# A change to a kernel

A Trainium2 kernel in raw Bass. Each change is traced through the code before it is run; then its result is given, and at the end why.

## The inputs

From the reference program:

~~~python
D_MODEL = 1024
BATCH = 1
SEQ = 256
DEPTH = 2
CHUNK = 64
Q_BLOCK = 128
PLE_DIM = 256
D_FF = 2816
CONV_DIM = 512
CONV_GROUPS = 8
CONV_K = 3
N_HEADS = 8
NOPE_DIM = 128
ROPE_DIM = 64
V_DIM = 128
Q_LORA = 384
KV_LORA = 256
ROPE_THETA = 10000.0
EPS = 1e-6
QK_DIM = NOPE_DIM + ROPE_DIM
ATTN_SCALE = QK_DIM ** -0.5
IN_SPLITS = (CONV_DIM, CONV_DIM, CONV_DIM, Q_LORA, KV_LORA, ROPE_DIM, D_MODEL, D_MODEL)
IN_COLS = sum(IN_SPLITS)
GLA_HEADS = 4
GLA_DK = D_MODEL // 2 // GLA_HEADS
GLA_DV = D_MODEL // GLA_HEADS
GLA_GATE_RANK = 16
GLA_TAU = 16.0
GLA_CHUNK = 64
NSA_HEADS = 16
NSA_GROUPS = 4
NSA_HPG = NSA_HEADS // NSA_GROUPS
NSA_HEAD_DIM = D_MODEL // NSA_HEADS
CMP_BLOCK = 32
CMP_STRIDE = 16
CMP_HIDDEN = 256
SLC_BLOCK = 64
SLC_TOP_N = 16
WINDOW = 512
ROPE_THETA_2 = 500000.0
ROT_DIM = NSA_HEAD_DIM // 4
N_EXPERTS = 16
N_EXPERT_GROUPS = 4
EXPERTS_PER_GROUP = N_EXPERTS // N_EXPERT_GROUPS
TOP_K = 2
D_FF_EXPERT = D_MODEL // 4
DN_ALPHA = (2 * DEPTH) ** 0.25
def setup_inputs(seed=0):
    out = dict(first_inputs(seed))
    for name, value in second_inputs(seed + 1).items():
        if name != "x":
            out[name + "_2"] = value
    return out
def setup_inputs(seed=0):
    import zlib
    import numpy as np
    out = dict(_drawn_inputs(seed))
    spreads = {}
    factors = {'nsa_cmp_pe_2': 2.721}
    for name, (base, spread) in spreads.items():
        noise = np.random.default_rng([zlib.crc32(name.encode()), seed]).standard_normal(out[name].shape)
        drawn = base * np.exp(spread * noise) if base else spread * noise
        out[name] = __import__('jax').numpy.asarray(drawn.astype(out[name].dtype))
    for name, factor in factors.items():
        out[name] = (out[name] * factor).astype(out[name].dtype)
    return out
~~~

## The kernel

This version passes the check below. Parts that the changes do not touch are left out, as marked.

~~~python
import math
from contextlib import ExitStack, contextmanager
import numpy as np
import concourse.bass as bass
from concourse import mybir
F32 = mybir.dt.float32
F32R = mybir.dt.float32r
BF16 = mybir.dt.bfloat16
I32 = mybir.dt.int32
ALU = mybir.AluOpType
ACT = mybir.ActivationFunctionType
AX = mybir.AxisListType
P = 128
T = 256
TT = T // P
D = 1024
KD = D // P
DEPTH = 2
# ... lines 19 to 24 left out
EPS, LN_EPS = 1e-6, 1e-5
GH, GDK, GDV, GRANK, GTAU = 4, 128, 256, 16, 16.0
NHEADS, NG, HPG, DH = 16, 4, 4, 64
NCMP = 15
CSTR = 16
CHID = 256
CROWS = NCMP * NG + 2
NE, EG = 16, 4
ALPHA = (2 * DEPTH) ** 0.25
# ... lines 34 to 37 left out
SIDE = 256
FF_TRIPS = DFF // SIDE
BLOCKS = EG + 1
TILES = BLOCKS * EG
MOE_UNITS = 3 * NE
NSA_UNITS = 22
# ... lines 44 to 49 left out
HALVES = [(0, 4), (4, 8)]
PIECES = [(0, 2), (2, 4), (4, 6), (6, 8)]
# ... lines 52 to 58 stand in the diff
SMALL = dict(layers=DEPTH * LAYER_COLS, final=8, b_gate=4, gla_g=2, ln_g=32, ln_b=32, w_low=128, w_up=512,
             w_router=128, b_router=16, w_gates=384, w2k=256, w2v=128, pe=32)
def moe_raws(first):
# ... lines 62 to 77 left out
LAYER_AT, _ = offsets(LAYER_SMALL)
# ... lines 79 to 84 left out
def constants():
    c = np.zeros((P, CONST_COLS), np.float32)
    def put(name, a):
        o, n = CONST_AT[name]
        c[:, o:o + n] = np.asarray(a, np.float32).reshape(a.shape[0], n)
# ... lines 90 to 95 stand in the diff
        for i in range(8):
            rot[h + 8 + i, h + i] = -1.0
# ... lines 98 to 115 left out
    seen = end[None, None, :] <= pos[:, :, None]
# ... lines 117 to 124 left out
    put("tile_base", np.broadcast_to(P * groups[None], (P, TT * EG)))
    put("tile_over", np.broadcast_to((EG - 1) * P - P * groups[None], (P, TT * EG)))
# ... lines 127 to 146 left out
    units = []
# ... lines 148 to 154 left out
        half = ROPE // 2
# ... lines 156 to 178 left out
    q, k, v, _, r = np.split(w, np.cumsum([nk, nk, nv, GRANK]), axis=1)
# ... lines 180 to 183 left out
    q, kc, vc, ks, vs, kw, vw, _ = np.split(w, np.cumsum([NHEADS * DH] + [n] * 6), axis=1)
# ... lines 185 to 198 left out
    def put(name, v):
        o, n = SMALL_AT[name]
        s[:v.shape[0], o:o + n] = v.reshape(v.shape[0], n)
# ... lines 202 to 214 left out
    lo = 2 * GH * GDK + GH * GDV
# ... lines 216 to 229 left out
    def more(self, sem, n=1, tag=""):
        key = sem.name + tag
        self.count[key] = self.count.get(key, 0) + n
        return self.at(sem, tag)
    def at(self, sem, tag=""):
# ... lines 235 to 243 left out
        before = dict(self.count)
# ... lines 245 to 252 left out
def two_blocks(nc, per_trip, stream, consts, masks, smalls, x_in, p_in, pos_in, out):
    n_units = stream.shape[0]
    with ExitStack() as ctx:
        def sb(name, shape, dt=F32):
            return ctx.enter_context(nc.sbuf_tensor(name, shape, dt))
        def sem(name):
            return ctx.enter_context(nc.semaphore(name))
# ... lines 260 to 263 left out
        x32 = sb("x32", [P, KD, T])
        x_hi = sb("x_hi", [P, KD, T], F32R)
        x_lo = sb("x_lo", [P, KD, T], F32R)
# ... lines 267 to 277 left out
        stats = sb("stats", [P, 64])
# ... lines 279 to 281 left out
        y_hi = nc.alloc_sbuf_tensor_at("y_hi", [P, KD, T], F32R, offset=y_at)
        y_lo = nc.alloc_sbuf_tensor_at("y_lo", [P, KD, T], F32R, offset=y_at + 4 * KD * T)
        raw_y = nc.alloc_sbuf_tensor_at("raw_y", [P, 2, UNIT], F32, offset=y_at)
        slots_x = nc.alloc_sbuf_tensor_at("slots_x", [P, BLOCKS, 2, KD, P], F32R, offset=arena_at)
        psa = ctx.enter_context(nc.psum_tensor("psa", [P, 4, 512], F32))
        psd = ctx.enter_context(nc.psum_tensor("psd", [P, 4, 512], F32))
        raws = [raw[:, s, :] for s in range(SLOTS)] + [x32[:].rearrange("p k t -> p (k t)")]
        raws += [raw_y[:, s, :] for s in range(2)]
        def psa_of(bank):
            return psa[:, bank, :]
        def psd_of(bank):
            return psd[:, bank, :]
# ... lines 294 to 301 left out
        def const(name):
            o, n = CONST_AT[name]
            return cst[:, o:o + n]
        def small(name):
            o, n = SMALL_AT[name]
            return sml[:, o:o + n]
# ... lines 308 to 310 left out
        ident, ones = const("ident"), const("ones")
# ... lines 312 to 351 left out
        gla_r = view(10240, KD, T)
# ... lines 353 to 356 left out
        sq8 = view(12288, KD, T)
# ... lines 358 to 366 left out
        logits_t = view(12288, T)
# ... lines 368 to 370 left out
        one_hot_t = x_flat[1][:, 0:BLOCKS * T].rearrange("p (b t) -> p b t", b=BLOCKS)
        hid_h, hid_l = (x_flat[i][:, 1536:2048].rearrange("p (n k s) -> p n k s", n=2, k=2) for i in range(2))
        token_h, token_l = (t[:].rearrange("p k t -> p (k t)").rearrange("p (a d) -> p a d", a=TT)
                            for t in (y_hi, y_lo))
# ... lines 375 to 380 stand in the diff
        nsa_v = view(6144, 2, TT, NG, 192)
# ... lines 382 to 384 left out
        nsa_vc = view(14336, NG, 2, P)
# ... lines 386 to 388 left out
        nsa_pt = view(11264, NG, T)
# ... lines 390 to 404 left out
        unit_done = sem("unit_done")
# ... lines 406 to 412 left out
        norm_in = sem("norm_in")
        low_in = sem("low_in")
        bank_done = sem("bank_done")
# ... lines 416 to 423 stand in the diff
        x_ready = sem("x_ready")
# ... lines 425 to 439 left out
        pe_out = sem("pe_out")
# ... lines 441 to 447 stand in the diff
        group_won, ranked, slots_known = sem("group_won"), sem("ranked"), sem("slots_known")
# ... lines 449 to 451 left out
        one_hot_turned, one_hot_copied = sem("one_hot_turned"), sem("one_hot_copied")
# ... lines 453 to 463 stand in the diff
        def _(sp):
            seen = Seen("sp", per_trip)
            n = DEPTH * LAYER_COLS
            for dst, src in ((sml[:, 0:n], smalls[:, 0:n]), (h[:], x_in)):
                sp.dma_start(dst, src).then_inc(stream_in, 16)
            ring = [0]
            def fetch(at):
                s = ring[0] % SLOTS
                ring[0] += 1
                for c, landed in zip(UNIT_HALVES, (raw_full[s], raw_rest[s])):
                    sp.wait_ge(lo_done, seen.more(lo_done))
                    sp.dma_start(raw[:, s, c], stream[at, :, c]).then_inc(landed, 16)
            def experts(at):
                order = moe_raws(ring[0] % SLOTS)
                fetched = seen.at(lo_done)
                for u, (n, part) in enumerate(MOE_ORDER):
                    r = order[u]
                    earlier = [v for v in range(u) if order[v] == r]
                    if n == NE and part == 0:
                        sp.wait_ge(group_known, seen.more(group_known))
                        group = sp.value_load(which_group[0:1, :], min_val=0, max_val=EG - 1)
                    if earlier:
                        sp.wait_ge(lo_done, 2 * (SLOTS + earlier[-1] + 1) + fetched)
# ... lines 487 to 493 stand in the diff
                    if u < SLOTS:
                        for c, landed in zip(UNIT_HALVES, (raw_full[r], raw_rest[r])):
                            sp.dma_start(raws[r][:, c], stream[source, :, c]).then_inc(landed, 16)
                    else:
                        sp.dma_start(raws[r], stream[source]).then_inc(raw_full[r], 16)
                ring[0] += len(MOE_ORDER)
                seen.more(lo_done, 2 * len(MOE_ORDER))
            dense = n_units - 2 * MOE_UNITS - NSA_UNITS
# ... lines 502 to 504 left out
            for j in range(dense // SLOTS * SLOTS, dense):
                fetch(j)
# ... lines 507 to 516 stand in the diff
            pool.wait_ge(stream_in, 32)
# ... lines 518 to 523 left out
            pool.tensor_copy(ident_bf[:], ident).then_inc(pool_ready, 1)
# ... lines 525 to 534 left out
        def _(act):
# ... lines 536 to 538 left out
            def step(ins):
                ins.then_inc(act_step, 1)
                act.wait_ge(act_step, seen.more(act_step))
            moe_ring = []
            def split_hi():
                s = ring[0] % SLOTS
                ring[0] += 1
                if moe_ring:
                    r = moe_ring.pop(0)
                    act.wait_ge(raw_full[r], seen.more(raw_full[r], 16))
                    act.wait_ge(unit_done, seen.more(unit_done, tag="slot"))
                    act.activation(w_hi[:, s, :], raws[r], ACT.Copy).then_inc(hi_done, 2)
                    return
                act.wait_ge(raw_full[s], seen.more(raw_full[s], 16))
                act.wait_ge(unit_done, seen.more(unit_done, tag="slot"))
                act.activation(w_hi[:, s, UNIT_HALVES[0]], raw[:, s, UNIT_HALVES[0]], ACT.Copy).then_inc(hi_done, 1)
                act.wait_ge(raw_rest[s], seen.more(raw_rest[s], 16))
                act.activation(w_hi[:, s, UNIT_HALVES[1]], raw[:, s, UNIT_HALVES[1]], ACT.Copy).then_inc(hi_done, 1)
            def split_x(pieces, src, hi, to=0):
                for a, b in pieces:
                    act.wait_ge(x32_ready, seen.more(x32_ready))
                    act.activation(hi[:, to + a:to + b, :], src[:, a:b, :], ACT.Copy).then_inc(xh_ready, 1)
# ... lines 561 to 575 left out
            def squares(src=h, n=KD, to=x32):
                act.activation(to[:, 0:n, :], src[:, 0:n, :], ACT.Square).then_inc(sq_ready, 1)
            def logs_and_powers():
                act.preload_act_table_set("natural_log_exp_and_others")
            def inverse_root(mean_square, features=D, eps=EPS):
                logs_and_powers()
# ... lines 582 to 611 stand in the diff
                    done = seen.more(unit_done, tag="result")
                    if after is not None:
                        act.wait_ge(unit_done, done)
                        after(j)
# ... lines 616 to 636 left out
            def moe(last):
# ... lines 638 to 655 left out
                def hidden_hi(n):
                    act.wait_ge(moe_turned, seen.more(moe_turned))
                    act.activation(hid_h[:, n % 2], psa[:, 2 + n % 2, 0:SIDE].rearrange("p (k s) -> p k s", k=2),
                                   ACT.Copy).then_inc(moe_hid_hi, 1)
                def out_hi(b):
                    for half in range(2):
                        if half == 0:
                            act.wait_ge(moe_out, seen.more(moe_out))
                        else:
                            act.wait_ge(unit_done, seen.more(unit_done, 1 if b < EG else 2, "result"))
                        act.activation(y_h[:, b, 512 * half:512 * half + 512], psd[:, 2 * (b % 2) + half, :],
                                       ACT.Copy).then_inc(moe_out_hi, 1)
# ... lines 668 to 674 stand in the diff
                tokens_hi(1)
# ... lines 676 to 789 left out
            act.activation(gla_kend, gla_t, ACT.Exp, scale=1.0 / GTAU).then_inc(act_out, 1)
            units(4)
            units(4, activate_to(gla_r, ACT.Silu))
            for i in range(GH):
                act.wait_ge(pe_to_act, seen.more(pe_to_act))
                act.activation(sq8[:, 2 * i:2 * i + 2, :], pair(i), ACT.Square).then_inc(head_squared, 1)
            logs_and_powers()
            act.wait_ge(stat_done, seen.more(stat_done))
            step(act.activation(gla_rs, psd[:, 0:2, :].rearrange("p a (b t) -> p (a b) t", b=2), ACT.Ln,
                                bias=LN_EPS, scale=1.0 / GDV))
# ... lines 800 to 808 stand in the diff
                for i0 in (0, 8):
                    act.activation(by_block(y_hi, a)[:, i0:i0 + 8, 0:60].rearrange("p i (c g) -> p i c g", g=NG),
                                   block_tokens(a, i0), ACT.Copy)
                act.activation(by_block(y_hi, a)[:, :, 60:62], pe_both, ACT.Copy).then_inc(xh_ready, 1)
# ... lines 813 to 820 left out
            act.activation(nsa_p, nsa_s, ACT.Exp, scale=DH ** -0.5).then_inc(act_out, 1)
            units(2)
            act.wait_ge(pe_to_act, seen.more(pe_to_act))
# ... lines 824 to 832 stand in the diff
            seen.more(unit_done, SLOTS, "result")
            ring = [0]
            def step(ins):
                ins.then_inc(dve_step, 1)
                dve.wait_ge(dve_step, seen.more(dve_step))
            def mark(signal):
                dve.drain().then_inc(signal, 1)
            def settle():
                dve.drain()
            moe_ring = []
            def split_lo():
                s = ring[0] % SLOTS
                ring[0] += 1
                if moe_ring:
                    r = moe_ring.pop(0)
                    dve.wait_ge(hi_done, seen.more(hi_done, 2))
                    dve.tensor_tensor(w_lo[:, s, :], raws[r], w_hi[:, s, :], ALU.subtract).then_inc(lo_done, 2)
                    return
                for c in UNIT_HALVES:
                    dve.wait_ge(hi_done, seen.more(hi_done))
                    dve.tensor_tensor(w_lo[:, s, c], raw[:, s, c], w_hi[:, s, c], ALU.subtract).then_inc(lo_done, 1)
            def split_x(pieces, src, hi, lo, to=0):
                for a, b in pieces:
                    dve.wait_ge(xh_ready, seen.more(xh_ready))
                    dve.tensor_tensor(lo[:, to + a:to + b, :], src[:, a:b, :], hi[:, to + a:to + b, :],
                                      ALU.subtract).then_inc(x_ready, 1)
            def operand_lo(j, gains, to):
                dve.wait_ge(xh_ready, seen.more(xh_ready))
                hi, lo = to
# ... lines 862 to 864 left out
                ins.then_inc(x_ready, 1)
            def fold_squares():
                dve.wait_ge(sq_ready, seen.more(sq_ready))
                step(dve.tensor_tensor(x32[:, 0:4, :], x32[:, 0:4, :], x32[:, 4:8, :], ALU.add))
                dve.tensor_tensor(x32[:, 0:2, :], x32[:, 0:2, :], x32[:, 2:4, :], ALU.add).then_inc(folded, 1)
            def wait_rstd():
# ... lines 871 to 904 stand in the diff
                    if not late_split:
                        split_lo()
                    done = seen.more(unit_done, tag="result")
                    if after is not None:
                        settle()
                        dve.wait_ge(unit_done, done)
                        ins = after(j)
                        if ins is not None:
                            ins.then_inc(evac, 1)
                    if late_split:
                        split_lo()
# ... lines 916 to 1095 left out
                def residual(j):
                    hj = h[:, 2 * j:2 * j + 2, :]
                    dve.tensor_tensor(hj, hj, pair(j), ALU.add).then_inc(norm_in, 1)
                    if j > 0:
                        operand_lo(j - 1, gain("ffn2"), (y_hi, y_lo))
# ... lines 1101 to 1202 left out
                ins.then_inc(for_pe, 1)
            units(2, None)
# ... lines 1205 to 1211 stand in the diff
                for k in range(*piece):
                    ins = dve.scalar_tensor_tensor(x32[:, k, :], x32[:, k, :], small("gla_g")[:, k % 2:k % 2 + 1],
                                                   gla_rs[:, i, :], ALU.mult, ALU.mult)
                ins.then_inc(x32_ready, 1)
# ... lines 1216 to 1227 stand in the diff
                    v = v.unsqueeze(3) if mine else v.unsqueeze(2)
                    return v.broadcast_to([P, n_x, EG, EG])
                full = slice(0, n_x * EG * EG)
# ... lines 1231 to 1240 left out
            def moe(last):
# ... lines 1242 to 1289 left out
                step(dve.scalar_tensor_tensor(r_over, rank, float(P), const("tile_over"), ALU.is_ge, ALU.mult))
                step(dve.tensor_tensor(r_slot, rank, const("tile_base"), ALU.add))
# ... lines 1292 to 1298 left out
                step(dve.scalar_tensor_tensor(r_big, psa[:, 1, TT * EG:TT * EG + EG], float(P), const("group"),
                                              ALU.is_gt, ALU.mult))
# ... lines 1301 to 1314 left out
                for n in range(TILES):
# ... lines 1316 to 1324 left out
                    if more or not last:
                        split_lo()
                    hidden_lo(n)
                    if more:
# ... lines 1329 to 1341 stand in the diff
                    dst = nsa_c32[:, kind, 2 * j:2 * j + 2, :]
                    dve.tensor_copy(dst[0:DH, :, :], pair(2 * kind + j)[0:DH])
                    return dve.tensor_copy(dst[DH:P, :, 0:T - 1], pair(2 * kind + j)[DH:P, :, 1:T])
# ... lines 1345 to 1453 left out
            dve.wait_ge(unit_done, seen.more(unit_done, tag="result"))
# ... lines 1455 to 1458 left out
            def branch_gate(t):
                head, branch = t // 2, t % 2
# ... lines 1461 to 1470 stand in the diff
            seen.more(lo_done, 2 * SLOTS)
            ring = [0]
            pending = []
            def take():
                s = ring[0] % SLOTS
                ring[0] += 1
                pe.wait_ge(lo_done, seen.more(lo_done, 2))
                return s
            def settle(leave=0):
                while len(pending) > leave:
                    signal = pending.pop(0)
                    pe.wait_ge(signal, seen.more(signal))
            def product(out, w, x, first, last, weights_move=False):
                (wh, wl), (xh, xl) = w, x
                for n, (a, b) in enumerate(((wh, xh), (wh, xl), (wl, xh))):
                    lhs, rhs = (b, a) if weights_move else (a, b)
                    ins = pe.matmul(out, lhs, rhs, start=first and n == 0, stop=last and n == 2,
                                    skip_group_check=True)
                return ins
            def parts(s, a, b):
                return w_hi[:, s, a:b], w_lo[:, s, a:b]
# ... lines 1492 to 1505 left out
            def dense(n, nk, blocks, operand, signal=evac, first_wait=(), k0=0, bank=0,
                      acc=psa):
                banks = max(1, blocks // 2)
                for j in range(n):
                    settle(4 // banks - 1)
                    b0 = 2 * ((bank + j * banks) % 4)
                    columns([block_of(b0 + i, acc) for i in range(blocks)], nk, operand, k0,
                            first_wait if j == 0 else ())
                    if signal is not None:
                        pending.append(signal)
            def stat(out, src, n=KD, signal=stat_done, wait=None, every=KD):
                for k in range(n):
                    if wait is not None and k % every == 0:
                        pe.wait_ge(wait, seen.more(wait))
                    ins = pe.matmul(out, ones, src[:, k, :], start=k == 0, stop=k == n - 1)
                if signal is not None:
                    ins.then_inc(signal, 1)
# ... lines 1523 to 1534 stand in the diff
                def down(last):
# ... lines 1536 to 1560 left out
                keep_warm(6, psa_of(2))
# ... lines 1562 to 1584 stand in the diff
                pe.matmul(psa[:, 1, 0:n], tri, r_win, start=True, stop=False, skip_group_check=True)
                pe.matmul(psa[:, 1, EG:EG + n], ones, r_win[:, 0:EG].unsqueeze(1).broadcast_to([P, 2, EG]),
                          start=False, stop=False, skip_group_check=True)
                pe.matmul(psa[:, 1, n:n + EG], ones, r_win[:, EG:n], start=False, stop=True,
                          skip_group_check=True).then_inc(ranked, 1)
# ... lines 1590 to 1613 left out
                def down(n):
# ... lines 1615 to 1619 left out
                    for half in range(2):
# ... lines 1621 to 1624 left out
                                          j == EG - 1 and k == 1, True)
# ... lines 1626 to 1637 stand in the diff
                pe.wait_ge(slots_lo, seen.more(slots_lo, 4))
                gate_up(0, 1)
                pe.wait_ge(gates_ready, seen.more(gates_ready))
                for b in range(BLOCKS):
                    for tt in range(TT):
                        ins = pe.matmul(psd[:, 3, b * NE:b * NE + NE], one_hot_f[:, tt, b * P:b * P + P],
                                        r_tmp[:, tt * NE:tt * NE + NE], start=b == 0 and tt == 0, stop=tt == 1,
                                        skip_group_check=True)
# ... lines 1646 to 1652 left out
                for k in range(KD):
                    for tt in range(TT):
                        for i in range(2):
                            ins = pe.matmul(psa[:, 2 + k // 4, (k % 4) * P:(k % 4) * P + P],
                                            token[i][:, tt, k * P:k * P + P], one_hot[:, tt, EG * P:BLOCKS * P],
                                            start=k % 4 == 0 and tt == 0 and i == 0, stop=tt == 1 and i == 1,
                                            skip_group_check=True)
                    if k in (3, 7):
                        ins.then_inc(gathered, 1)
                for n in range(1, TILES):
# ... lines 1663 to 1665 left out
                    turn(n - 1)
# ... lines 1667 to 1685 stand in the diff
                              skip_group_check=True)
# ... lines 1687 to 1698 left out
                def weigh(t):
                    pe.wait_ge(pt_ready, seen.more(pt_ready))
                    first, last = t % per_out == 0, t % per_out == per_out - 1
# ... lines 1702 to 1710 left out
                    pe.matmul(out, v0, probs_t[t % 2][:, 0:T], start=first and not opened, stop=False,
                              skip_group_check=True)
                    ins = pe.matmul(out[:, P:T], v1, probs_t[t % 2][:, T:384], start=False, stop=last,
                                    skip_group_check=True)
                    if last:
                        ins.then_inc(pv_done, 1)
                for t in range(items + 3):
                    if t < items:
                        score(t)
                    if t == 2:
                        settle()
                    if 0 <= t - 2 < items:
# ... lines 1723 to 1728 stand in the diff
            seen.more(norm_in, 4)
            seen.more(sq_ready)
            with seen.loop(pe, "layers", DEPTH):
                feed_forward("ffn1", FF_TRIPS)
                for j, n in enumerate((2, 1, 2, 2)):
                    dense(1, KD, n, x, first_wait=STARTS if j == 0 else (), bank=j)
                    if j == 0:
                        stat(psd[:, 3, 0:T], x32, 2, wait=folded)
# ... lines 1737 to 1847 left out
            for i in range(GH):
                for dv in range(2):
                    v0 = i * GDV + dv * P
                    for tt in range(TT):
                        pe.matmul(psa[:, i, dv * T + tt * P:dv * T + tt * P + P], gla_v[:, tt, v0:v0 + P],
                                  gla_scores[:, 2 * i + tt, :], start=dv == 0 and tt == 0, stop=False,
                                  skip_group_check=True)
# ... lines 1855 to 1860 left out
            for i in range(GH):
                pe.wait_ge(head_squared, i + 1)
                for k in range(2):
# ... lines 1864 to 1874 stand in the diff
                ins.then_inc(pe_out, 1)
            dense(4 + 2, KD, 2, x, first_wait=STARTS)
# ... lines 1877 to 1956 left out
            def nsa_values(t):
                head, branch = t // 2, t % 2
# ... lines 1959 to 1969 stand in the diff
    a = {name: np.asarray(v) for name, v in inputs.items()}
# ... lines 1971 to 1994 left out
~~~

## The check

Each version is built for the chip and then run in the instruction-level simulator with its race detector on. The run must end, and the outputs must be finite and agree with the reference within bounds. A version can fail by a data race, a semaphore race, a deadlock, NaN or inf, wrong values, a read of memory that it has not written, or a refusal by the build. The simulator fills memory that was never written with NaN and refuses most reads of bytes that still belong to an earlier tile.

## Change 1, to the kernel above

~~~diff
--- before.py
+++ after.py
@@ -52,7 +52,7 @@
 STARTS = (0, 2, 4, 6)
 CONSTS = dict(ident=128, ones=128, same_chunk=128, rot=128, cosk=256, sink=256,
               cosc=60, sinc=60, cmask=64, any_key=2, inv_freq=1, lower=16,
-              earlier=128, tile_base=8, tile_over=8, group=4)
+              earlier=128, tile_base=8, tile_over=8, group=4, alpha_ident=128)
 MASK_COLS = 2 * 3 * P
 LAYER_SMALL = dict(ffn1=8, mix=8, qn=3, kvn=2, conv=12, ffn2=8, ple=8)
 LAYER_COLS = sum(LAYER_SMALL.values())
@@ -90,6 +90,7 @@
     p = np.arange(P)
     put("ident", np.eye(P))
     put("ones", np.ones((P, P)))
+    put("alpha_ident", ALPHA * np.eye(P))
     put("same_chunk", (p[:, None] // CHUNK == p[None] // CHUNK) & (p[:, None] <= p[None]))
     rot = np.zeros((P, P))
     for h in range(0, P, DH):
@@ -375,6 +376,12 @@
         y_h = slots_x[:, :, 0].rearrange("p b k s -> p b (k s)")
         y_l = slots_x[:, :, 1].rearrange("p b k s -> p b (k s)")
         scatter_banks = [psd_of(2), psd_of(3), psa_of(0), psa_of(2)]
+        n_tok = x32[:].rearrange("p k t -> p (k t)").rearrange("p (a d) -> p a d", a=TT)
+        parts_bn = stats[:, 0:48].rearrange("p (a j s) -> p a j s", a=TT, s=6)
+        tok_mv = stats[:, 48:52].rearrange("p (a s) -> p a s", s=2)
+        tok_rstd, tok_shift = stats[:, 52:54], stats[:, 54:56]
+        turn_psd = [psd_of(b) for b in range(4)]
+        turn_rest = [psd_of(0), psd_of(1), psa_of(1), psa_of(3)]
         nsa_q = view(0, KD, T)
         nsa_ks = view(2048, NG, 2, T)
         nsa_kw = view(4096, NG, 2, T)
@@ -416,8 +423,6 @@
         sq_ready = sem("sq_ready")
         folded = sem("folded")
         stat_done = sem("stat_done")
-        mean_done = sem("mean_done")
-        xm_ready = sem("xm_ready")
         rstd_ready = sem("rstd_ready")
         x32_ready = sem("x32_ready")
         xh_ready = sem("xh_ready")
@@ -441,7 +446,14 @@
         pe_to_act = sem("pe_to_act")
         dve_step = sem("dve_step")
         act_step = sem("act_step")
-        normed = sem("normed")
+        heads_read = sem("heads_read")
+        z_done = sem("z_done")
+        moments_known = sem("moments_known")
+        tok_rstd_ready = sem("tok_rstd_ready")
+        shift_ready = sem("shift_ready")
+        first_normal, second_normal = sem("first_normal"), sem("second_normal")
+        turned = sem("turned")
+        even_normed, odd_normed = sem("even_normed"), sem("odd_normed")
         token_out, token_hi = sem("token_out"), sem("token_hi")
         logits_out, logits_copied, logits_turned = sem("logits_out"), sem("logits_copied"), sem("logits_turned")
         scores_ready = sem("scores_ready")
@@ -453,11 +465,16 @@
         moe_silu, moe_hid, moe_turned = sem("moe_silu"), sem("moe_hid"), sem("moe_turned")
         moe_hid_hi, moe_hid_lo = sem("moe_hid_hi"), sem("moe_hid_lo")
         moe_out, moe_out_hi, moe_out_lo = sem("moe_out"), sem("moe_out_hi"), sem("moe_out_lo")
-        result_ready = sem("result_ready")
         stored = sem("stored")
         block = ctx.enter_context(nc.Block())
         def pair(bank):
             return psa[:, bank, :].rearrange("p (a t) -> p a t", a=2)
+        def projected(tt, half):
+            return psa[:, 2 * half:2 * half + 2, tt * T:tt * T + T]
+        def scattered(tt, half):
+            return scatter_banks[2 * half + tt].rearrange("p (a t) -> p a t", a=2)
+        def normal(tt, half):
+            return n_tok[:, tt, 512 * half:512 * half + 512].rearrange("p (a t) -> p a t", a=2)
         def four(half, acc=psa):
             return acc[:, 2 * half:2 * half + 2, :].rearrange("p a (b t) -> p (a b) t", b=2)
         @block.sync
@@ -487,7 +504,7 @@
                     elif r < SLOTS:
                         sp.wait_ge(lo_done, 2 * (u + 1) + fetched)
                     elif r == RAW_X:
-                        sp.wait_ge(normed, seen.more(normed, 4))
+                        sp.wait_ge(turned, seen.more(turned, 4))
                     elif r == RAW_Y:
                         sp.wait_ge(gathered, seen.more(gathered, KD + 2))
                     source = at + 3 * n + part if n < NE else group * (3 * EG) + (at + 3 * (n - NE) + part)
@@ -507,10 +524,13 @@
             experts(dense)
             for j in range(NSA_UNITS):
                 fetch(dense + MOE_UNITS + j)
+            seen.more(turned, 4)
             experts(dense + MOE_UNITS + NSA_UNITS)
-            sp.wait_ge(result_ready, 1)
-            sp.dma_start(out, h[:]).then_inc(stored, 16)
-            sp.wait_ge(stored, 16)
+            for half in range(2):
+                sp.wait_ge(even_normed, 2 * 3 + half + 1)
+                sp.wait_ge(odd_normed, 2 * 3 + half + 1)
+                sp.dma_start(out[:, 4 * half:4 * half + 4, :], h[:, 4 * half:4 * half + 4, :]).then_inc(stored, 16)
+            sp.wait_ge(stored, 2 * 16)
         @block.gpsimd
         def _(pool):
             n = DEPTH * LAYER_COLS
@@ -582,30 +602,39 @@
                 act.wait_ge(stat_done, seen.more(stat_done))
                 step(act.activation(rstd[:], mean_square, ACT.Ln, bias=eps, scale=1.0 / features))
                 act.activation(rstd[:], rstd[:], ACT.Exp, scale=-0.5).then_inc(rstd_ready, 1)
-            def layer_norm(i, split=True, ahead=0):
-                for a, b in HALVES:
-                    act.wait_ge(xm_ready, seen.more(xm_ready))
-                    act.activation(sq8[:, a:b, :], x32[:, a:b, :], ACT.Square).then_inc(sq_ready, 1)
-                for _ in range(ahead):
-                    split_hi()
-                inverse_root(psa[:, 3, 0:T], D, LN_EPS)
-                if ahead:
-                    for lo, hi in PIECES:
-                        act.wait_ge(x32_ready, seen.more(x32_ready))
-                        for k in range(lo, hi):
-                            c = i * KD + k
-                            ins = act.activation(h[:, k, :], x32[:, k, :], ACT.Identity,
-                                                 scale=small("ln_g")[:, c:c + 1], bias=small("ln_b")[:, c:c + 1])
-                        ins.then_inc(normed, 1)
-                elif split:
-                    for lo, hi in PIECES:
-                        act.wait_ge(x32_ready, seen.more(x32_ready))
-                        for k in range(lo, hi):
-                            c = i * KD + k
-                            ins = act.activation(h[:, k, :], x32[:, k, :], ACT.Identity,
-                                                 scale=small("ln_g")[:, c:c + 1], bias=small("ln_b")[:, c:c + 1])
+            def token_norm(i, z, banks, split=False):
+                logs_and_powers()
+                act.wait_ge(moments_known, seen.more(moments_known))
+                step(act.activation(tok_rstd, tok_mv[:, :, 1], ACT.Ln, bias=LN_EPS))
+                act.activation(tok_rstd, tok_rstd, ACT.Exp, scale=-0.5).then_inc(tok_rstd_ready, 1)
+                act.wait_ge(shift_ready, seen.more(shift_ready))
+                for tt in range(TT):
+                    ins = act.activation(normal(tt, 1), z(tt, 1), ACT.Identity, scale=tok_rstd[:, tt:tt + 1],
+                                         bias=tok_shift[:, tt:tt + 1])
+                ins.then_inc(second_normal, 1)
+                def scale_and_shift(pair_of):
+                    act.wait_ge(turned, seen.more(turned, 2))
+                    for k in (2 * pair_of, 2 * pair_of + 1):
+                        c = i * KD + k
+                        ins = act.activation(h[:, k, :], banks[pair_of][:, (k % 2) * T:(k % 2) * T + T], ACT.Identity,
+                                             scale=small("ln_g")[:, c:c + 1], bias=small("ln_b")[:, c:c + 1])
+                    if split:
                         step(ins)
-                        act.activation(x_hi[:, lo:hi, :], h[:, lo:hi, :], ACT.Copy).then_inc(xh_ready, 1)
+                    else:
+                        ins.then_inc(odd_normed, 1)
+                def high(j):
+                    lo, hi = PIECES[j]
+                    act.activation(x_hi[:, lo:hi, :], h[:, lo:hi, :], ACT.Copy).then_inc(xh_ready, 1)
+                if not split:
+                    scale_and_shift(1)
+                    scale_and_shift(3)
+                    return
+                seen.more(odd_normed, 2)
+                for j in (0, 2):
+                    act.wait_ge(even_normed, seen.more(even_normed))
+                    high(j)
+                    scale_and_shift(j + 1)
+                    high(j + 1)
             def units(n, after=None):
                 for j in range(n):
                     split_hi()
@@ -668,7 +697,7 @@
                 moe_ring.extend(moe_raws(ring[0] % SLOTS)[3:])
                 tokens_hi(0)
                 act.wait_ge(logits_out, seen.more(logits_out))
-                act.activation(logits_t[0:NE, :], psd[0:NE, 1, 0:T], ACT.Copy).then_inc(logits_copied, 1)
+                act.activation(logits_t[0:NE, :], psd[0:NE, 0, 0:T], ACT.Copy).then_inc(logits_copied, 1)
                 act.preload_act_table(ACT.Sigmoid)
                 act.wait_ge(logits_turned, seen.more(logits_turned))
                 act.activation(r_s, psd[:, 2, 0:TT * NE], ACT.Sigmoid).then_inc(scores_ready, 1)
@@ -800,9 +829,11 @@
             act.activation(gla_rs, gla_rs, ACT.Exp, scale=-0.5).then_inc(rstd_ready, 1)
             split_x(PIECES, x32, y_hi)
             units(4)
-            layer_norm(0, ahead=1)
+            token_norm(0, projected, turn_psd)
+            seen.more(even_normed, 2)
+            split_hi()
             moe(last=False)
-            layer_norm(1)
+            token_norm(1, scattered, turn_rest, split=True)
             units(4 + 2 + 2)
             act.wait_ge(x32_ready, seen.more(x32_ready))
             for a in range(2):
@@ -824,9 +855,10 @@
             act.activation(nsa_pt, four(1, psd), ACT.Copy).then_inc(pt_copied, 1)
             attention(2 * NHEADS, DH ** -0.5, nsa_probs, nsa_probs_t, 4)
             units(4)
-            layer_norm(2, ahead=1)
+            token_norm(2, projected, turn_psd)
+            split_hi()
             moe(last=True)
-            layer_norm(3, split=False)
+            token_norm(3, scattered, turn_rest)
         @block.vector
         def _(dve):
             seen = Seen("dve", per_trip)
@@ -871,34 +903,33 @@
                 dve.wait_ge(rstd_ready, seen.more(rstd_ready))
             def times_rstd(dst, src, n=2):
                 return dve.tensor_tensor(dst, src, rstd[:].unsqueeze(1).broadcast_to([P, n, T]), ALU.mult)
-            def layer_norm(i, split=True, ahead=0):
-                dve.wait_ge(mean_done, seen.more(mean_done))
-                mean = psd[:, 0, 0:T].unsqueeze(1).broadcast_to([P, 4, T])
-                for a, b in HALVES:
-                    dve.scalar_tensor_tensor(x32[:, a:b, :], mean, -1.0 / D, h[:, a:b, :],
-                                             ALU.mult, ALU.add).then_inc(xm_ready, 1)
-                for _ in range(ahead):
-                    split_lo()
-                wait_rstd()
+            def moments_of(banks_of_piece, j):
+                for tt, bank in banks_of_piece:
+                    dve.bn_stats(parts_bn[:, tt, j, :], bank)
+            def token_norm(i, z, banks, chunks, split=False):
+                settle()
+                for tt in range(TT):
+                    ins = dve.bn_aggr(tok_mv[:, tt, :], parts_bn[:, tt, 0:chunks, :])
+                ins.then_inc(moments_known, 1)
+                dve.wait_ge(tok_rstd_ready, seen.more(tok_rstd_ready))
+                dve.scalar_tensor_tensor(tok_shift, tok_mv[:, :, 0], -1.0, tok_rstd, ALU.mult,
+                                         ALU.mult).then_inc(shift_ready, 1)
+                for tt in range(TT):
+                    ins = dve.tensor_scalar(normal(tt, 0), z(tt, 0), tok_mv[:, tt, 0:1], tok_rstd[:, tt:tt + 1],
+                                            ALU.subtract, ALU.mult)
+                ins.then_inc(first_normal, 1)
                 g, b = small("ln_g"), small("ln_b")
-                if ahead:
-                    for lo, hi in PIECES:
-                        times_rstd(x32[:, lo:hi, :], x32[:, lo:hi, :]).then_inc(x32_ready, 1)
-                    return
+                for pair_of in (0, 2):
+                    dve.wait_ge(turned, seen.more(turned))
+                    seen.more(turned)
+                    for k in (2 * pair_of, 2 * pair_of + 1):
+                        c = i * KD + k
+                        ins = dve.tensor_scalar(h[:, k, :], banks[pair_of][:, (k % 2) * T:(k % 2) * T + T],
+                                                g[:, c:c + 1], b[:, c:c + 1], ALU.mult, ALU.add)
+                    ins.then_inc(even_normed, 1)
                 if split:
-                    for j, (lo, hi) in enumerate(PIECES):
-                        times_rstd(x32[:, lo:hi, :], x32[:, lo:hi, :]).then_inc(x32_ready, 1)
-                        if j > 0:
-                            split_x([PIECES[j - 1]], h, x_hi, x_lo)
-                    split_x([PIECES[3]], h, x_hi, x_lo)
-                    return
-                for lo, hi in PIECES:
-                    step(times_rstd(x32[:, lo:hi, :], x32[:, lo:hi, :]))
-                    for k in range(lo, hi):
-                        c = i * KD + k
-                        ins = dve.tensor_scalar(h[:, k, :], x32[:, k, :], g[:, c:c + 1], b[:, c:c + 1],
-                                                ALU.mult, ALU.add)
-                ins.then_inc(result_ready, 1)
+                    settle()
+                    split_x(PIECES, h, x_hi, x_lo)
             def units(n, after, early=False):
                 for j in range(n):
                     late_split = early and j == n - 1
@@ -1205,7 +1236,8 @@
             dve.wait_ge(gate_out, seen.more(gate_out, 4))
             for i in range(GH):
                 dve.wait_ge(head_squared, i + 1)
-                dve.tensor_tensor(x32[:, 2 * i:2 * i + 2, :], pair(i), gla_r[:, 2 * i:2 * i + 2, :], ALU.mult)
+                dve.tensor_tensor(x32[:, 2 * i:2 * i + 2, :], pair(i), gla_r[:, 2 * i:2 * i + 2, :],
+                                  ALU.mult).then_inc(heads_read, 1)
             settle()
             wait_rstd()
             for i, piece in enumerate(PIECES):
@@ -1216,12 +1248,12 @@
                 if i > 0:
                     split_x([PIECES[i - 1]], x32, y_hi, y_lo)
             split_x([PIECES[3]], x32, y_hi, y_lo)
-            def scaled_residual(j):
-                hj = h[:, 2 * j:2 * j + 2, :]
-                dve.scalar_tensor_tensor(hj, hj, ALPHA, pair(j), ALU.mult, ALU.add).then_inc(norm_in, 1)
+            def projected_moments(j):
+                moments_of([(tt, psa[:, j, tt * T:tt * T + T]) for tt in range(TT)], j)
             mark(arena_free)
-            units(4, scaled_residual, early=True)
-            layer_norm(0, ahead=1)
+            units(4, projected_moments)
+            token_norm(0, projected, turn_psd, 4)
+            split_lo()
             def beats(score, n, n_x):
                 def at(t, mine):
                     v = t[:, 0:n_x * EG].rearrange("p (x e) -> p x e", e=EG)
@@ -1329,13 +1361,11 @@
                         split_lo()
                 out_lo(BLOCKS - 1)
                 seen.more(unit_done, 3 * TILES, "result")
-                for i in range(4):
-                    hb = h[:, 2 * i:2 * i + 2, :]
-                    dve.wait_ge(bank_done, seen.more(bank_done))
-                    dve.scalar_tensor_tensor(hb, hb, ALPHA, scatter_banks[i].rearrange("p (a t) -> p a t", a=2),
-                                             ALU.mult, ALU.add).then_inc(norm_in, 1)
+                for piece in range(4):
+                    dve.wait_ge(z_done, seen.more(z_done))
+                    moments_of([(piece % 2, scatter_banks[piece])], piece // 2)
             moe(last=False)
-            layer_norm(1)
+            token_norm(1, scattered, turn_rest, 2, split=True)
             units(4, copy_to(nsa_q))
             def shifted(kind):
                 def after(j):
@@ -1461,10 +1491,11 @@
                 return g_c[:, :, head, 1 + branch]
             attention(2 * NHEADS, DH ** -0.5, nsa_probs, branch_gate, per_out=4)
             split_lo()
-            units(4, scaled_residual, early=True)
-            layer_norm(2, ahead=1)
+            units(4, projected_moments)
+            token_norm(2, projected, turn_psd, 4)
+            split_lo()
             moe(last=True)
-            layer_norm(3, split=False)
+            token_norm(3, scattered, turn_rest, 2)
         @block.tensor
         def _(pe):
             seen = Seen("pe", per_trip)
@@ -1523,12 +1554,34 @@
             def keep_warm(n, bank):
                 for _ in range(n):
                     pe.matmul(bank, zero[:, 0:P], zero[:], start=True, stop=True, skip_group_check=True)
-            def layer_norm(after=18):
-                settle()
-                stat(psd[:, 0, 0:T], h, signal=mean_done, wait=norm_in, every=2)
-                keep_warm(8, psd_of(1))
-                stat(psa[:, 3, 0:T], sq8, wait=sq_ready, every=4)
-                keep_warm(after, psd_of(1))
+            def residual(out, tt, ks, first=False):
+                for n, k in enumerate(ks):
+                    pe.matmul(out[:, n * P:n * P + P], h[:, k, tt * P:tt * P + P], const("alpha_ident"),
+                              start=first and n == 0, stop=False, skip_group_check=True)
+            def projected_residual(bank):
+                for tt in range(TT):
+                    residual(psa[:, bank, tt * T:tt * T + T], tt, (2 * bank, 2 * bank + 1), first=tt == 0)
+            def out_projection(first_wait=()):
+                for j in range(4):
+                    s = take()
+                    for tt in range(TT):
+                        t0 = slice(tt * P, tt * P + P)
+                        for k in range(KD):
+                            if j == 0 and tt == 0 and k in first_wait:
+                                pe.wait_ge(x_ready, seen.more(x_ready))
+                            ins = product(psa[:, j, tt * T:tt * T + T], parts(s, k * SIDE, k * SIDE + SIDE),
+                                          (y_hi[:, k, t0], y_lo[:, k, t0]), False, k == KD - 1, True)
+                    ins.then_inc(unit_done, 1)
+            def token_norm(banks):
+                keep_warm(12, banks[3])
+                for half, ready in enumerate((first_normal, second_normal)):
+                    pe.wait_ge(ready, seen.more(ready))
+                    for pair_of in (2 * half, 2 * half + 1):
+                        for k in (2 * pair_of, 2 * pair_of + 1):
+                            for tt in range(TT):
+                                c = (k % 2) * T + tt * P
+                                ins = pe.transpose(banks[pair_of][:, c:c + P], n_tok[:, tt, k * P:k * P + P], ident)
+                        ins.then_inc(turned, 1)
             def feed_forward(label, trips, operand=x, hid=y):
                 def gate_up(bank, waits=()):
                     columns([block_of(2 * bank), block_of(2 * bank + 1)], KD, operand, 0, waits)
@@ -1562,23 +1615,28 @@
                 down(True)
             def moe():
                 tri, w = const("earlier"), small("w_router").rearrange("p (k e) -> p k e", k=KD)
+                def tokens(ks):
+                    for k in ks:
+                        c = (k % 4) * P
+                        for tt in range(TT):
+                            ins = pe.transpose(psa[:, 2 * (k // 4) + tt, c:c + P], h[:, k, tt * P:tt * P + P], ident)
+                            if k % 4 == 3:
+                                ins.then_inc(token_out, 1)
                 for j, piece in enumerate(PIECES):
-                    pe.wait_ge(normed, seen.more(normed))
+                    ready = (even_normed, odd_normed)[j % 2]
+                    pe.wait_ge(ready, seen.more(ready))
                     for k in range(*piece):
-                        ins = pe.matmul(psd[0:NE, 1, 0:T], w[:, k, :], h[:, k, :], start=k == 0, stop=k == KD - 1)
-                    if j == 3:
-                        ins.then_inc(logits_out, 1)
-                    for tt in range(TT):
-                        for k in range(*piece):
-                            c = (k % 4) * P
-                            ins = pe.transpose(psa[:, 2 * (k // 4) + tt, c:c + P], h[:, k, tt * P:tt * P + P], ident)
-                        if j in (1, 3):
-                            ins.then_inc(token_out, 1)
+                        ins = pe.matmul(psd[0:NE, 0, 0:T], w[:, k, :], h[:, k, :], start=k == 0, stop=k == KD - 1)
+                    if j == 1:
+                        tokens(range(4))
+                ins.then_inc(logits_out, 1)
+                tokens((4, 5))
                 pe.wait_ge(logits_copied, seen.more(logits_copied))
                 for tt in range(TT):
                     ins = pe.transpose(psd[:, 2, tt * NE:tt * NE + NE], logits_t[0:NE, tt * P:tt * P + P],
                                        ident[0:NE, 0:NE])
                 ins.then_inc(logits_turned, 1)
+                tokens((6, 7))
                 keep_warm(22, psd_of(3))
                 pe.wait_ge(group_won, seen.more(group_won))
                 n = TT * EG
@@ -1626,12 +1684,13 @@
                         if j == EG - 1 and half == 0:
                             ins.then_inc(moe_out, 1)
                     ins.then_inc(unit_done, 1)
-                def scatter(f, blocks):
-                    out = scatter_banks[f // 2][:, (f % 2) * T:(f % 2) * T + T]
+                def scatter(piece, blocks):
+                    half, tt = piece // 2, piece % 2
                     for b in blocks:
                         for y_part in (y_h, y_l):
-                            ins = pe.matmul(out, y_part[:, b, f * P:f * P + P], one_hot_t[:, b, :],
-                                            start=b == 0 and f % 2 == 0 and y_part is y_h, stop=b == EG,
+                            ins = pe.matmul(scatter_banks[piece], one_hot_t[:, b, tt * P:tt * P + P],
+                                            y_part[:, b, 512 * half:512 * half + 512],
+                                            start=b == 0 and y_part is y_h, stop=b == EG and y_part is y_l,
                                             skip_group_check=True)
                     return ins
                 gate_up(0, 0)
@@ -1667,19 +1726,19 @@
                     gate_up(n, 1)
                     down(n - 1)
                 pe.wait_ge(moe_out_lo, seen.more(moe_out_lo, 2))
-                for f in range(4):
-                    scatter(f, range(EG))
+                for piece in (0, 1):
+                    scatter(piece, range(EG))
                 turn(TILES - 1)
-                for f in range(4, KD):
-                    scatter(f, range(EG))
+                for piece in (2, 3):
+                    scatter(piece, range(EG))
                 down(TILES - 1)
-                for f in range(KD):
-                    if f % 4 == 0:
+                for piece in range(4):
+                    residual(scatter_banks[piece], piece % 2, range(4 * (piece // 2), 4 * (piece // 2) + 4))
+                for piece in range(4):
+                    if piece % 2 == 0:
                         pe.wait_ge(moe_out_lo, seen.more(moe_out_lo))
-                    ins = scatter(f, (EG,))
-                    if f % 2 == 1:
-                        ins.then_inc(bank_done, 1)
-            def attention(items, mask, scores, lhs_v, probs, probs_t, per_out=1, before=None):
+                    scatter(piece, (EG,)).then_inc(z_done, 1)
+            def attention(items, mask, scores, lhs_v, probs, probs_t, per_out=1, before=None, meanwhile=None):
                 def score(t):
                     out = psa[:, t % 4, 0:384]
                     pe.matmul(out, ident_bf[:], mask_bf[:, mask * 384:mask * 384 + 384], start=True, stop=False,
@@ -1723,6 +1782,8 @@
                         turn(t - 2)
                     if 0 <= t - 3:
                         weigh(t - 3)
+                if meanwhile is not None:
+                    meanwhile()
                 pe.wait_ge(o_done, seen.more(o_done, 2))
             pe.wait_ge(for_pe, seen.more(for_pe))
             keep_warm(44, psa_of(2))
@@ -1864,11 +1925,14 @@
                     ins = pe.matmul(psd[:, i // 2, (i % 2) * T:(i % 2) * T + T], ones, sq8[:, 2 * i + k, :],
                                     start=k == 0, stop=k == 1, skip_group_check=True)
             ins.then_inc(stat_done, 1)
-            keep_warm(22, psd_of(3))
-            dense(4, KD, 2, y, signal=None, first_wait=STARTS)
-            layer_norm()
+            for bank in range(4):
+                pe.wait_ge(heads_read, bank + 1)
+                projected_residual(bank)
+            keep_warm(6, psd_of(3))
+            out_projection(STARTS)
+            token_norm(turn_psd)
             moe()
-            layer_norm()
+            token_norm(turn_rest)
             def rotated(banks, src):
                 for b in range(src.shape[1] // 2):
                     ins = pe.matmul(banks[:, b, :], const("rot"), src[:, 2 * b:2 * b + 2, :], start=True, stop=True)
@@ -1959,11 +2023,12 @@
                 c = DH if head % 2 == 0 else 0
                 return [nsa_v[:, branch, k, head // HPG, c:c + P] for k in range(TT)]
             attention(2 * NHEADS, 1, nsa_scores, nsa_values, nsa_probs, nsa_probs_t, 4,
-                      lambda j: (nsa_vc[:, j // 2, j % 2, :], nsa_pt[:, j // 2, :]))
-            dense(4, KD, 2, y, signal=None)
-            layer_norm()
+                      lambda j: (nsa_vc[:, j // 2, j % 2, :], nsa_pt[:, j // 2, :]),
+                      meanwhile=lambda: [projected_residual(bank) for bank in range(4)])
+            out_projection()
+            token_norm(turn_psd)
             moe()
-            layer_norm(after=0)
+            token_norm(turn_rest)
 def kernel(**inputs):
     import concourse.bacc as bacc
     from concourse.bass_utils import run_bass_kernel_spmd
~~~

### Trace

1. Hunks in order.
- CONSTS gains `alpha_ident=128`; `constants()` puts `ALPHA * np.eye(P)`.
- New views: `n_tok` over `x32`, `parts_bn`/`tok_mv`/`tok_rstd`/`tok_shift` over `stats[:, 0:56]`, `turn_psd` = psd0..3, `turn_rest` = psd0, psd1, psa1, psa3.
- Semaphores `mean_done`, `xm_ready`, `normed`, `result_ready` go. `heads_read`, `z_done`, `moments_known`, `tok_rstd_ready`, `shift_ready`, `first_normal`, `second_normal`, `turned`, `even_normed`, `odd_normed` come.
- SP: the RAW_X wait moves to `turned`; the store is split in two halves on `even_normed` and `odd_normed`.
- ACT and DVE: `layer_norm` becomes `token_norm` (four calls); `logits_t` is copied from psd0; `heads_read` is added; moments come from PSUM.
- PE: residual by matmul, `out_projection`, `token_norm` with transposes, a reordered `moe` start, and scatter in token layout.

2. Does the residual reach PSUM correctly? For bank 0, tt=0: `pe.matmul(out[:, n*P...], h[:, k, tt*P...], const("alpha_ident"), start=first and n == 0)`. The result is h.T times ALPHA, 128 tokens by 128 features. The start flag clears the bank's bits once; the other three 128-column blocks find clear bits and overwrite, which the Trainium skill (PSUM page) gives for a group without `first_mm`. `product(..., False, k == KD - 1, True)` then uses x [P,128] as stationary and 256 weight columns as moving, adding features 256j..256j+255. `projected(tt, half)` reads banks 2half, 2half+1 at tt*256: a matching layout.

3. Is psa free at the first residual? DVE waits `head_squared` i+1, reads `pair(i)` and increments `heads_read`; PE waits `heads_read` bank+1. ACT's square of the same bank precedes through `head_squared`. In the NSA part the residual comes after all `weigh` calls, which wait for `pt_ready`; the score reads behind it are in lines left out.

4. Statistics. `stats` has 64 columns and the views reach 56. Projected: j=0..3, two tt, 256 elements each, aggregated over 4 chunks. Scattered: pieces 0..3 give (tt, chunk) = (0,0), (1,0), (0,1), (1,1), 512 elements each, over 2 chunks. `settle()` stands before `bn_aggr`. ACT reads `tok_mv` after `moments_known`; DVE reads `tok_rstd` after `tok_rstd_ready`; ACT reads the shift after `shift_ready`. These chains close.

5. Is `x32` overwritten too early? DVE writes its half after `tok_rstd_ready`, which follows ACT's earlier reads on ACT's own queue. ACT writes its half after `shift_ready`, which follows DVE's reads. PE transposes after `first_normal` and `second_normal`. SP refills x32 after `turned` reaches 4 in the first MoE; with `seen.more(turned, 4)` for norm 1, the second MoE waits for 12, the end of norm 2. That count is right.

6. Counts of `turned` at readers. PE adds 4 per norm. ACT waits 2, 4; DVE waits 1, 3 and consumes 2, 4 silently. In norm 1 they are 6, 8 and 5, 7. Each reader opens its bank only after that bank's transposes.

7. Banks in norm 1: z lies in psd2, psd3, psa0, psa2 and the transposes go to psd0, psd1, psa1, psa3. Block 4's output was in psd0/1, and PE waited for both `moe_out_lo` halves before the last scatters, so they are evacuated. No overlap with z.

8. Who increments the two normed semaphores, norm by norm?
- `even_normed`: DVE, `ins.then_inc(even_normed, 1)` for pair_of 0 and 2, regardless of split. Totals after norms 0, 1, 2, 3: 2, 4, 6, 8.
- `odd_normed`: ACT, only under `else: ins.then_inc(odd_normed, 1)`. Norm 1 has `split=True` and takes `step(ins)`, which increments only `act_step`. Totals: 2, 2, 4, 6.
ACT's `seen.more(odd_normed, 2)` only changes ACT's own count and increments nothing.

9. What does PE wait for? Its only uses are in `moe`: `ready = (even_normed, odd_normed)[j % 2]`, `pe.wait_ge(ready, seen.more(ready))`. First MoE: even 1, odd 1, even 2, odd 2, all correct. PE's `token_norm` contains no `seen.more(even_normed, ...)`, and none stands between the first `moe()` and the second. The name is new, so left-out unchanged lines cannot consume it. Second MoE: even 3, odd 3, even 4, odd 4. But `even_normed` is already 4 from norm 1. The even waits can therefore be passed before DVE has written anything of h for norm 2; 5 and 6 would mark that.

10. Does another chain order them? In norm 2 PE waits `first_normal` and `second_normal`. DVE signals `first_normal` before `dve.tensor_scalar(h[:, k, :], banks[pair_of]...)`; ACT signals `second_normal` after `shift_ready`, also earlier. After the last transpose PE goes to `pe.matmul(psd[0:NE, 0, 0:T], w[:, k, :], h[:, k, :], ...)` for k=0,1. DVE writes h[:, 0:2] and reads psd0 after `turned` 9. Nothing from that DVE work reaches PE: h is write against read, and psd0 is DVE read against PE write in the same bank and quadrants. At j=1 odd 3 covers only ACT's pair 1. At j=2, even 4 is also stale, so reading h[:, 4:6] is unordered with DVE's write of pair 2, begun only after `turned` 11. This is a data race whatever the timing.

11. Is the second-norm ACT wait likewise off? ACT consumes 2 after norm 0 and waits 3, 4 in norm 1: correct. The fault is PE's alone.

12. End of SP: half 0 waits `even_normed` 7, which arrives in norm 3, then `odd_normed` 7. The total is 6 by step 8. SP would wait for ever, and the output would never be stored. This is certain, but lies after norm 3.

13. Remaining: token transposes into psa0/1 follow DVE's `first_normal`, and into psa2/3 follow `second_normal`. `token_out` still gets 2 + 2. `logits_out` comes before features 6 and 7 are turned, and ACT's copy needs it and the first two `token_out`, which PE's `tokens(range(4))` gives before it, so no cycle. Scatter output is [tokens, 512 features] with the one-hot as stationary; its start flag is set once per bank and the residual accumulates before block 4. Right.

14. Weighing: two faults follow from the counts. The stale `even_normed` waits open h and psd0 to PE in the second MoE, before the final store wait can hang. The race is unordered on every schedule and is met earlier, so the race detector is expected to report it first; the hang at `odd_normed` 7 is the second candidate.

Verdict before the run: it fails with a data race (chance of passing: 2 in 100).

### Result

The version failed with a data race.

~~~text
PsumBankConflict: PSUM bank conflict (core 0): DVE READ(psd) and the earlier PE WRITE(psd) both use PSUM bank 4, partitions 0-31, and nothing orders them: the earlier instruction is PE instruction #13275 and engine DVE is only synchronized with PE instructions through #13261.
Prior Instruction I-11808 :  PE Matmult out=[dt.float32@psd_set:[[2048, 16], [1, 256]]] in=[dt.float32@h_set+256:[[2048, 128], [1, 256]], dt.float32@sml_set+832:[[1760, 128], [1, 16]]] start_tensor_calc=False stop_tensor_calc=False tile_size=(128, 32) tile_position=(0, 0) 
Current Instruction I-5105 : DVE TensorScalarPtr wait:S[turned]>=9 out=[dt.float32@h_set:[[2048, 128], [1, 256]]] in=[dt.float32@psd_set:[[2048, 128], [1, 256]], dt.float32@sml_set+128:[[1760, 128], [1, 1]], dt.float32@sml_set+160:[[1760, 128], [1, 1]]] op0=AluOpType.mult reverse0=False op1=AluOpType.add reverse1=False apply_transpose=False is_tensor_scalar_addr=False is_scalar_tensor_tensor=False is_tensor_tensor_scan=False negate_second_output=False 
Prior Instruction Traceback:
  File
~~~

## Trying a fix

Steps 9 and 10 found this: the DVE read at turned>=9 is norm 2's pair 0, and the PE matmul from h_set+256 is k=1 of the second MoE's router, let into psd bank 0 by a stale even_normed. Step 12's odd_normed target is mended too.

~~~diff
--- before.py
+++ after.py
@@ -529,5 +529,5 @@
             for half in range(2):
                 sp.wait_ge(even_normed, 2 * 3 + half + 1)
-                sp.wait_ge(odd_normed, 2 * 3 + half + 1)
+                sp.wait_ge(odd_normed, 2 * 2 + half + 1)
                 sp.dma_start(out[:, 4 * half:4 * half + 4, :], h[:, 4 * half:4 * half + 4, :]).then_inc(stored, 16)
             sp.wait_ge(stored, 2 * 16)
@@ -1934,4 +1934,5 @@
             moe()
             token_norm(turn_rest)
+            seen.more(even_normed, 2)
             def rotated(banks, src):
                 for b in range(src.shape[1] // 2):
~~~

PE now waits for even_normed 5 and 6, which DVE raises after norm 2's reads of psd0 and psd2 and its writes of h. The odd waits 3 and 4 already match. SP waits for odd_normed 5 and 6, ACT's two increments of norm 3, beside even_normed 7 and 8. No target exceeds its total and no cycle appears. The remaining risk is a later fault in the second MoE or the last norm that the race hid. Chance of passing: 90 in 100.

The patched version passed the check.

The passing run bears out both mended counts together, but neither hunk was tested alone and the patched version was not run on a chip. The patch cures the fault: PE's router matmuls wait for norm 2's own signals, and SP asks for counts that ACT supplies. It gives up no part of the change and no valid overlap. The PE count could equally be advanced inside PE's `token_norm`, on its call with `turn_rest`.

## Why change 1 failed

A wait must name a count that the semaphore cannot reach before the increment that the waiting engine needs. The rule is in the code, since a semaphore total keeps every increment whether or not the waiting engine counted it.

Before the change, `normed` was signalled only in ACT's `if ahead` branch. The norms without `ahead` did not raise it, so PE's own count stayed equal to the total. The router also wrote psd bank 1, while DVE took the mean from psd bank 0.

The final store shows the converse rule: a wait's target must not exceed what its increments can supply, or the run never ends.

On a chip the PSUM page gives `PSUM_COLLISION` and wrong reads if the two accesses overlap. PE could also overwrite bank 0 or read old h. How often timing would expose this was not run.

The trace in hindsight. Steps 8 to 10 decided the case, and the forecast of a race before the hang was right. One phrase of step 10 is too wide: "in the same bank and quadrants". `psd[0:NE, ...]` with NE=16 writes only quadrant 0-31.

The second fault, in step 12, holds on recount, but the failing run stopped before reaching it. The patched version lacks it, because `2 * 2 + half + 1` asks for 5 and 6.

Step 3 left the readers of the score banks before the NSA residual to left-out lines. The repair does not touch that order and the patched version passed the check, which settles the doubt for the simulator only.

To carry over. When a helper called several times signals cumulative semaphores, tabulate increments per call, branch by branch, against each waiting engine's own count. An engine that skips the waits in one call must still advance its count before its next wait on that semaphore if that call increments it, and a final constant must leave out the calls that do not.
